# A change to a kernel

A Trainium2 kernel in Tile for eight cores. Each change is traced through the code before it is run; then its result is given, and at the end why.

## The inputs

From the reference program:

~~~python
D_MODEL = 2048
BATCH = 1
SEQ = 256
DEPTH = 1
GRID_W = 64
CTX_LEN = 256
N_HEADS_ATTN = 16
HEAD_DIM = 64
D_ATTN = N_HEADS_ATTN * HEAD_DIM
D_MIX = D_MODEL
D_CONV = D_MIX - D_ATTN
N_CONV_GROUPS = 16
CONV_WIDTH = 3
WIN_H = 8
WIN_W = 16
ROW_BLOCK = 2
D_FF = 5632
ROPE_BASE = 10000.0
EPS = 1e-6
N_MOD = 9
SPLITS = (D_ATTN, 2 * D_ATTN, 3 * D_ATTN, 3 * D_ATTN + D_CONV, 3 * D_ATTN + 2 * D_CONV)
D_IN = 3 * D_ATTN + 3 * D_CONV
kernel_name = "hybrid_na_shortconv_macaron_dit_layer"
_drawn_inputs = setup_float32
def setup_float32(seed: int = 0) -> dict:
    key = jax.random.key(0)
    ks = jax.random.split(key, 24)
    f32 = jnp.float32
    L, D = DEPTH, D_MODEL
    def nrm(k, shape, s):
        return jax.random.normal(k, shape, f32) * s
    def gain(k, shape):
        return 1.0 + 0.05 * jax.random.normal(k, shape, f32)
    return {
        "x": nrm(ks[0], (BATCH, SEQ, D), 1.0),
        "c": nrm(ks[1], (BATCH, D), 1.0),
        "ctx": nrm(ks[2], (BATCH, CTX_LEN, D), 1.0),
        "c_ctx": nrm(ks[3], (D,), 1.0),
        "w_ada": nrm(ks[4], (L, D, N_MOD * D), 0.5 * D ** -0.5),
        "b_ada": nrm(ks[5], (L, N_MOD * D), 0.02),
        "ff1_norm": gain(ks[6], (L, D)),
        "ff1_w_in": nrm(ks[7], (L, D, 2 * D_FF), D ** -0.5),
        "ff1_w_out": nrm(ks[8], (L, D_FF, D), D_FF ** -0.5),
        "mix_norm": gain(ks[9], (L, D)),
        "w_in": nrm(ks[10], (L, D, D_IN), D ** -0.5),
        "q_norm": gain(ks[11], (L, HEAD_DIM)),
        "k_norm": gain(ks[12], (L, HEAD_DIM)),
        "rpb": nrm(ks[13], (L, N_HEADS_ATTN, 2 * WIN_H - 1, 2 * WIN_W - 1), 0.1),
        "conv_w": nrm(ks[14], (L, CONV_WIDTH, D_CONV), CONV_WIDTH ** -0.5),
        "conv_b": nrm(ks[15], (L, D_CONV), 0.02),
        "out_norm_attn": gain(ks[16], (L, D_ATTN)),
        "out_norm_conv": gain(ks[17], (L, D_CONV)),
        "w_out": nrm(ks[18], (L, D_MIX, D), D_MIX ** -0.5),
        "ff2_norm": gain(ks[19], (L, D)),
        "ff2_w_in": nrm(ks[20], (L, D, 2 * D_FF), D ** -0.5),
        "ff2_w_out": nrm(ks[21], (L, D_FF, D), D_FF ** -0.5),
    }
def setup_float32(seed=0):
    import zlib
    import numpy as np
    out = dict(_drawn_inputs(seed))
    spreads = {}
    factors = {'ff1_norm': 7.116,
     'mix_norm': 2.911,
     'q_norm': 8.0,
     'k_norm': 8.0,
     'rpb': 40.716,
     'conv_b': 64.0,
     'out_norm_attn': 25.79,
     'out_norm_conv': 25.75,
     'ff2_norm': 8.0}
    for name, (base, spread) in spreads.items():
        noise = np.random.default_rng([zlib.crc32(name.encode()), seed]).standard_normal(out[name].shape)
        drawn = base * np.exp(spread * noise) if base else spread * noise
        out[name] = __import__('jax').numpy.asarray(drawn.astype(out[name].dtype))
    for name, factor in factors.items():
        out[name] = (out[name] * factor).astype(out[name].dtype)
    return out
def setup_inputs():
    return {k: jnp.asarray(v).astype(jnp.bfloat16) for k, v in setup_float32(0).items()}
~~~

## The kernel

This version passes the check below. Parts that the changes do not touch are left out, as marked.

~~~python
import numpy as np
import ml_dtypes
import concourse.bass as bass
import concourse.tile as tile
from concourse import mybir
BF = mybir.dt.bfloat16
F32 = mybir.dt.float32
F16 = mybir.dt.float16
HS = 2.0 ** -6
ALU = mybir.AluOpType
ACT = mybir.ActivationFunctionType
AX = mybir.AxisListType
GROUPS = [list(range(8))]
D = 2048
EPS = 1e-6
_ALL = ("core_a", "core_b", "hbm")
def input_shard_spec():
    return {
        "ff1_norm": (None, _ALL),
        "mix_norm": (None, _ALL),
        "ff2_norm": (None, _ALL),
        "rpb": (None, _ALL, None, None),
        "conv_w": (None, None, _ALL),
        "conv_b": (None, _ALL),
        "out_norm_attn": (None, _ALL),
        "out_norm_conv": (None, _ALL),
        "ff1_w_out": (None, _ALL, None),
    }
def _tables():
# ... lines 30 to 35 left out
    rope = np.stack([np.tile(cs.T, (2, 1)), np.tile(sn.T, (2, 1))], 1).astype(np.float32)
# ... lines 37 to 41 left out
    mask = np.tile(m, (2, 4))[::-1]
# ... lines 43 to 49 left out
def kernel(tc, ins, outs):
# ... lines 51 to 55 left out
    SYNC = mybir.DependencyInfo(mybir.DependencyClass.Sync, mybir.DependencyReason.DATA)
    pid = nc.sync.partition_id()
    ET = mybir.EngineType
# ... lines 59 to 64 left out
    ):
        def T(shape, dt=F32, name=None, tag=None, pool=ap, **kw):
            return pool.tile(shape, dt, name=name, tag=tag or name, **kw)
        nbank = [0]
        rot = list(range(8))
        def PS(shape, dt=F32, bank=None):
            b = rot[nbank[0] % len(rot)] if bank is None else bank
            nbank[0] += bank is None
            return pp.tile(shape, dt, name=f"bank{b}", tag=f"bank{b}")
        hist = []
        DEPTH = [4]
        def bulk(out, in_, depth=None, after=None):
            depth = depth or DEPTH[0]
            i = nc.sync.dma_start(out=out, in_=in_)
            if len(hist) >= depth:
                tc.add_manual_dep(i.ins, hist[-depth].ins.name, SYNC, reason="throttle")
            if after is not None:
                tc.add_manual_dep(i.ins, after.ins.name, SYNC, reason="throttle")
            hist.append(i)
            return i
# ... lines 85 to 101 left out
        ADA_SLOT = {1: "wq0", 0: "wq1", 2: "wm0", 4: "wm1", 3: "wm2", 5: "ada", 7: "wq0", 6: "wq1", 8: "wq2"}
        def load_ada(j, after=None):
            t = wp.tile([128, 16, 256], BF, name=f"ada{j}", tag=ADA_SLOT[j])
            for hf in range(2):
                bulk(t[:, hf * 8:(hf + 1) * 8, :], wada[:, hf * 8:(hf + 1) * 8, bass.ds(pid * 256 + j * 2048, 256)], after=after)
                after = None
            ada_sb[j] = t
        load_ada(1)
        for cc in range(2):
            nc.sync.dma_start(out=par[12 + 9 * cc:21 + 9 * cc, :], in_=bav[:, bass.ds(pid * 2 + cc, 1), :].rearrange("j c q -> j (c q)"))
        load_ada(0)
        for nm, r0, n in rows:
# ... lines 114 to 119 left out
        def load_ffin(v, nm, ks, ts, after=None):
            for k in ks:
                t = wp.tile([128, 2, 704], BF, name=f"{nm}{k}", tag=f"ffin{k}")
                bulk(t[:], v[:, k, :, bass.ds(pid * 704, 704)], after=after)
                after = None
                ts.append(t)
        w1 = []
        load_ffin(w1v, "w1_", range(4), w1)
        w1o = [wp.tile([128, 2, 2048], BF, name=f"w1o{i}", tag=f"wq{i}") for i in (2,)]
        nc.vector.memset(w1o[0][64:128, 1, :], 0.0)
# ... lines 130 to 141 left out
        def rsqrt(dst, src, scale, bias, shape, nm):
# ... lines 143 to 149 left out
            for off in (-3.0, -12.0):
                o = dst if off == -12.0 else y[:]
                if m <= 2:
                    for c in range(m):
                        nc.vector.scalar_tensor_tensor(t[:, c:c + 1], y[:, c:c + 1], y[:, c:c + 1], x[:, c:c + 1], ALU.mult, ALU.mult)
                else:
                    nc.vector.tensor_tensor(t[:], y[:], y[:], ALU.mult)
                    nc.vector.tensor_tensor(t[:], t[:], x[:], ALU.mult)
                nc.vector.scalar_tensor_tensor(o, t[:], off, y[:], ALU.add, ALU.mult)
        def norm_a(i, t, nm):
            ss = T([128, 1], F32, f"{nm}ss{i}")
            junk = T([128, 2048], BF, f"junk{nm}{i}", tag="snd0")
            nc.scalar.activation(junk[:], t[:], ACT.Square, accum_out=ss[:])
            rs = T([128, 1], F32, f"{nm}rs{i}")
            rsqrt(rs[:], ss[:], 1.0 / D, EPS, [128, 1], f"{nm}{i}")
            nc.vector.tensor_scalar(t[:].bitcast(F16), t[:], rs[:], None, ALU.mult)
        def norm_b(xT, i, t):
            t16 = t[:].bitcast(F16)
            for g in range(2):
                ps = PS([128, 8, 128], F16)
                for k in range(8):
                    kk = g * 8 + k
                    nc.tensor.transpose(ps[:, k, :], t16[:, kk * 128:(kk + 1) * 128], ident16[:])
                (nc.vector.tensor_copy if g else nc.scalar.copy)(xT[:, g * 8:(g + 1) * 8, i * 128:(i + 1) * 128], ps[:])
        xnT = T([128, 16, 256], F16, "xnT")
        cnT = T([128, 16, 256], F16, "cnT")
        norm_a(0, xt[0], "x")
        norm_a(1, xt[1], "x")
        norm_b(xnT, 0, xt[0])
        pps = PS([128, 32], BF)
        nc.tensor.transpose(pps[:, :30], par[:30, :], ident[:30, :30])
        pt = T([128, 32], F32, "pt", pool=cp)
        nc.vector.tensor_copy(pt[:, :30], pps[:, :30])
        pb1 = T([128, 18], F32, "pb1", pool=cp)
        nc.vector.tensor_scalar(pb1[:], pt[:, 12:30], 1.0, None, ALU.add)
        def ada_mm(j, bank=None):
            ps = PS([128, 2, 2], F32, bank)
            for h in range(2):
                for k in range(16):
                    nc.tensor.matmul(ps[:, h, :], lhsT=ada_sb[j][:, k, h * 128:(h + 1) * 128], rhs=csv[:, k, :], start=(k == 0), stop=(k == 15))
            return ps
        def bias2(j, b=None):
            src = (pt[:, 12:30] if b is None else b[:]).rearrange("p (c j) -> p j c", c=2)[:, j]
            return src.unsqueeze(2).to_broadcast([128, 2, 2])
        def ada_scale(j, grow, dst, mul=1.0, bank=None):
            ps = ada_mm(j, bank)
            t = T([128, 2, 2], F32, f"adat{j}")
            nc.vector.tensor_tensor(t[:], ps[:], bias2(j, pb1), ALU.add)
            g = pt[:, grow:grow + 2].unsqueeze(2).to_broadcast([128, 2, 2])
            if mul != 1.0:
                nc.vector.scalar_tensor_tensor(dst, t[:], float(mul), g, ALU.mult, ALU.mult)
            else:
                nc.vector.tensor_tensor(dst, t[:], g, ALU.mult)
        def ada_shift(j, dst, bank=None):
            ps = ada_mm(j, bank)
            nc.vector.tensor_tensor(dst, ps[:], bias2(j), ALU.add)
        def ada_gate(j, dst, mul):
            ps = ada_mm(j)
            nc.vector.tensor_tensor(dst, ps[:], bias2(j), ALU.add)
            if mul != 1.0:
                nc.vector.tensor_scalar(dst, dst, mul, None, ALU.mult)
        def ag(out, in_, pat, stream=None, extra=()):
            pairs = [(out, in_, pat)] + list(extra)
            with tc.collective(replica_groups=GROUPS, shared_outs=[o for o, _, _ in pairs], sems=1, stream=stream) as cc:
                (recv,) = cc.sems
                n = 0
                for o, i, p in pairs:
                    n += cc.remote_dma_broadcast_einops(o, i, remote_sem=recv, repeat=p, sizes={"a": 4, "p": 16} if "(a p)" in p else None)
                cc.wait_inc(recv, n, acquire=[o for o, _, _ in pairs])
        def ag2(out, in_, out2, in2, mid=None):
            with tc.collective(replica_groups=GROUPS, shared_outs=[out, out2], sems=2) as cc:
                r0, r1 = cc.sems
                n0 = cc.remote_dma_broadcast_einops(out, in_, remote_sem=r0, repeat="R p f -> S p R f")
                if mid:
                    mid()
                n1 = cc.remote_dma_broadcast_einops(out2, in2, remote_sem=r1, repeat="R p f -> S p R f")
                cc.wait_inc(r0, n0, acquire=[out])
                cc.wait_inc(r1, n1, acquire=[out2])
        def a2a(out, in_, stream=None):
            with tc.collective(replica_groups=GROUPS, shared_outs=[out], sems=1, stream=stream) as cc:
                (recv,) = cc.sems
                n = cc.remote_dma_broadcast_einops(out, in_, remote_sem=recv, rearrange="R p S f -> S p R f")
                cc.wait_inc(recv, n, acquire=[out])
        def keep_warm(n):
            ps = PS([128, 512], F32)
            for _ in range(n):
                nc.tensor.matmul(ps[:], lhsT=ident, rhs=cbf[:, 0:512], start=True, stop=True)
        m1s = T([128, 2, 4], F32, "m1s")
        m1 = T([128, 8, 2, 4], F32, "m1")
# ... lines 239 to 246 left out
        for j, nm in enumerate(("q_norm", "k_norm")):
# ... lines 248 to 251 left out
        for qt in range(2):
            for h in range(2):
                for a in range(2):
                    off = h * 465 + (7 - (2 * qt + 1 - a)) * 31 + 15 - 63
                    src = bass.AP(rp[:].tensor, off, [[1, 64], [31, 4], [1, 64]])
                    nc.gpsimd.dma_start(out=bias[a * 64:(a + 1) * 64, qt, h, :].rearrange("p (r c) -> p r c", r=4), in_=src)
        def modulate_k(dst, src, mods, k, v):
            g, b = mods[:, k // 2, k % 2, v:v + 1], mods[:, k // 2, k % 2, 2 + v:3 + v]
            if k % 2:
                return nc.scalar.activation(dst, src, ACT.Identity, bias=b, scale=g)
            return nc.vector.tensor_scalar(dst, src, g, b, ALU.mult, ALU.add)
        def lhs_in(w, k, f):
            c = f * 128 if f < 5 else (768 + (f - 5) * 128 if f < 10 else 640)
            return w[k][:].rearrange("p s c -> p (s c)")[:, c:c + 128]
        hx = xnT
        hidx = T([128, 6, 256], F16, "hidx")
        hidc = T([128, 6, 256], F16, "hidc")
        nc.vector.memset(hidx[64:128, 5, :], 0.0)
        nc.vector.memset(hidc[64:128, 5, :], 0.0)
        def silu_to(src, n, nm, p=128):
            t = T([128, n], F32, nm, tag={"s5x": "s50", "s5c": "s51"}.get(nm, nm))
            nc.scalar.activation(t[:p], src, ACT.Silu)
            return t
        def swiglu(dst, s, lo, hi):
            nc.vector.scalar_tensor_tensor(dst[0:64], lo, HS, s[0:64], ALU.mult, ALU.mult)
            if hi is not None:
                nc.vector.scalar_tensor_tensor(dst[64:128], hi, HS, s[64:128], ALU.mult, ALU.mult)
# ... lines 279 to 281 left out
        for k in range(16):
            i = modulate_k(hx[:, k, :], xnT[:, k, :], m1, k, 0)
            if k == 0:
                m1_here = i
        load_ffin(w1v, "w1_", range(4, 5), w1, after=m1_here)
        ct = [T([128, 2048], BF, f"ct{i}", tag=f"rcv{i}") for i in range(2)]
        bulk(ct[0][:], ins["ctx"][0, 0:128, :])
        load_ffin(w1v, "w1_", range(5, 8), w1)
        bulk(ct[1][:], ins["ctx"][0, 128:256, :])
        load_ffin(w1v, "w1_", range(8, 16), w1)
        xs = T([128, 2, 256], BF, "xs")
        csd = T([128, 2, 256], BF, "csd")
# ... lines 294 to 298 left out
        w1o = [wp.tile([128, 2, 2048], BF, name=f"w1o{i}", tag=f"wq{i}") for i in range(2)] + w1o
        for k in range(6):
            n = 128 if k < 5 else 64
            bulk(w1o[k // 2][:n, k % 2, :], ins["ff1_w_out"][0, k * 128:k * 128 + n, :])
        wo = wp.tile([128, 16, 256], BF, name="wo", tag="wo")
        wov = ins["w_out"][0].rearrange("(k p) c -> p k c", p=128)
        wmix = [wp.tile([128, 16, 2, 128], BF, name=f"wmix{i}", tag=f"wm{i}") for i in range(3)]
        wmv = ins["w_in"][0].rearrange("(k p) (s c) -> p k s c", p=128, s=6)
        for i in range(3):
            for k in range(0, 16, 4):
                for s in range(2):
                    bulk(wmix[i][:, k:k + 4, s, :], wmv[:, k:k + 4, 2 * i + s, bass.ds(pid * 128, 128)])
        DEPTH[0] = 2
        load_ada(5)
        for hf in range(2):
            bulk(wo[:, hf * 8:(hf + 1) * 8, :], wov[:, hf * 8:(hf + 1) * 8, bass.ds(pid * 256, 256)])
        for k in range(16):
            if k in (8, 12):
                i = (k - 8) // 4
                norm_a(i, ct[i], "c")
                norm_b(cnT, i, ct[i])
                if i == 1:
                    for kk in range(16):
                        modulate_k(cnT[:, kk, :], cnT[:, kk, :], m1, kk, 1)
            for i in range(5):
                nc.tensor.matmul(banks[i][:, 0:256], lhsT=lhs_in(w1, k, i), rhs=hx[:, k, :], start=(k == 0), stop=(k == 15), skip_group_check=True)
                nc.tensor.matmul(banks[i][:, 256:512], lhsT=lhs_in(w1, k, 5 + i), rhs=hx[:, k, :], start=False, stop=(k == 15), skip_group_check=True)
            nc.tensor.matmul(banks[5][:, 0:256], lhsT=lhs_in(w1, k, 10), rhs=hx[:, k, :], start=(k == 0), stop=(k == 15), skip_group_check=True)
        rot[:] = [6, 7, 5, 0, 1, 2, 3, 4]
        nbank[0] = 0
        prev = banks[5][64:128, 0:256]
        s5 = silu_to(banks[5][0:64, 0:256], 256, "s5x", 64)
        for i in range(5):
            s = silu_to(banks[i][:, 0:256], 256, f"sil{i % 2}")
            swiglu(hidx[:, i, :], s, prev, banks[i][0:64, 256:512])
            prev = banks[i][64:128, 256:512]
        swiglu(hidx[:, 5, :], s5, prev, None)
        hc = cnT
        class FFIn:
            def __init__(self, w, h, n, nm):
                self.w, self.h, self.n, self.nm = w, h, n, nm
                ps = PS([128, n], F32)
                for k in range(16):
                    nc.tensor.matmul(ps[:], lhsT=lhs_in(w, k, 10), rhs=h(k), start=(k == 0), stop=(k == 15))
                self.prev = ps[64:128, :]
                self.s5 = silu_to(ps[0:64, :], n, f"s5{nm}", 64)
            def pair(self, i, dst, dst5):
                n = self.n
                ps = PS([128, 2, n], F32)
                for s in range(2):
                    for k in range(16):
                        nc.tensor.matmul(ps[:, s, :], lhsT=lhs_in(self.w, k, 5 * s + i), rhs=self.h(k), start=(k == 0), stop=(k == 15))
                s = silu_to(ps[:, 0, :], n, f"sil{i % 2}")
                swiglu(dst, s, self.prev, ps[0:64, 1, :])
                self.prev = ps[64:128, 1, :]
                if i == 4:
                    swiglu(dst5, self.s5, self.prev, None)
        ffc = FFIn(w1, lambda k: hc[:, k, :], 256, "c")
        gate1 = T([128, 2, 2], F32, "gate1")
        g2 = T([128, 2, 2], F32, "g2")
        s2 = T([128, 2, 2], F32, "s2")
        for i in range(5):
            ffc.pair(i, hidc[:, i, :], hidc[:, 5, :])
            if i == 0:
                ada_gate(2, gate1[:], 0.5 / HS)
            elif i == 1:
                ada_scale(4, 2, g2[:], HS)
            elif i == 2:
                ada_shift(3, s2[:])
        w2 = []
        load_ffin(w2v, "w2_", range(6), w2)
        class FF2In:
            def __init__(self, w, h, n, nm):
                self.w, self.h, self.n, self.nm = w, h, n, nm
                ps = PS([128, n + 1], F32)
                for k in range(16):
                    nc.tensor.matmul(ps[:], lhsT=lhs_in(w, k, 10), rhs=h[:, k, 0:n + 1], start=(k == 0), stop=(k == 15))
                self.ps0 = ps
            def begin(self, rb):
                n, self.rb, ps = self.n, rb, self.ps0
                bi = T([128, 1], F32, f"ffb5{self.nm}")
                nc.scalar.copy(bi[:], ps[:, n:n + 1])
                t = T([128, n], F32, f"fft5{self.nm}", tag="cgs")
                nc.vector.tensor_tensor(t[:], ps[:, 0:n], rb, ALU.mult)
                self.prev = (t[64:128], bi[64:128])
                self.s5 = T([128, n], F32, f"s5{self.nm}", tag=f"s5{self.nm[-1]}")
                nc.scalar.activation(self.s5[0:64], t[0:64], ACT.Silu, bias=bi[0:64], scale=1.0)
            def pair(self, i):
                n = self.n
                ps = PS([128, 2, n + 1], F32)
                for s in range(2):
                    for k in range(16):
                        nc.tensor.matmul(ps[:, s, :], lhsT=lhs_in(self.w, k, 5 * s + i), rhs=self.h[:, k, 0:n + 1], start=(k == 0), stop=(k == 15))
                return ps
            def finish(self, i, ps, dst, dst5):
                n = self.n
                bi = T([128, 2], F32, f"ffb{i % 3}")
                nc.scalar.copy(bi[:], ps[:, :, n])
                t = T([128, 2, n], F32, f"fft{i % 3}", tag=("ta0", "tb0", "tc0")[i % 3])
                nc.vector.tensor_tensor(t[:], ps[:, :, 0:n], self.rb.unsqueeze(1).to_broadcast([128, 2, n]), ALU.mult)
                s = T([128, n], F32, f"sil{i % 3}h", tag=f"sil{i % 2}")
                nc.scalar.activation(s[:], t[:, 0, :], ACT.Silu, bias=bi[:, 0:1], scale=1.0)
                nc.vector.scalar_tensor_tensor(dst[0:64], self.prev[0], self.prev[1], s[0:64], ALU.add, ALU.mult)
                nc.vector.scalar_tensor_tensor(dst[64:128], t[0:64, 1, :], bi[0:64, 1:2], s[64:128], ALU.add, ALU.mult)
                self.prev = (t[64:128, 1, :], bi[64:128, 1:2])
                if i == 4:
                    nc.vector.scalar_tensor_tensor(dst5[0:64], self.prev[0], self.prev[1], self.s5[0:64], ALU.add, ALU.mult)
        def shard_T(src, nm):
            o = T([128, 2, 256], F32, nm)
            ps = PS([128, 2, 256], BF)
            for h in range(2):
                for t in range(2):
                    nc.tensor.transpose(ps[:, h, t * 128:(t + 1) * 128], src[:, t, h * 128:(h + 1) * 128], ident)
            nc.vector.tensor_copy(o[:], ps[:])
            return o
# ... lines 414 to 419 left out
        for nm, v in (("d", HS * HS * EPS), ("h", 64 * EPS), ("o", EPS)):
            eps[nm] = T([128, 1], F32, f"eps{nm}")
            nc.vector.memset(eps[nm][:], v)
        def ars(dst, src, scale, nm):
            nc.scalar.activation(dst, src, ACT.Abs_reciprocal_sqrt, bias=eps[nm][:], scale=scale)
        warm = T([128, 1], F32, "warm")
        ars(warm[:], ones[:, 0:1], 1.0, "o")
        xTs = shard_T(xs, "xTs")
        cTs = shard_T(csd, "cTs")
        tap2 = T([128, 2, 128], BF, "tap2", tag="xs")
        tap = [tap2[:, 0, :], tap2[:, 1, :], T([128, 128], BF, "tap")[:]]
        for i in range(3):
            nc.vector.tensor_scalar(tap[i], ident, pt[:, 8 + i:9 + i], None, ALU.mult)
        def ff1_out_part(hid, half, snd, Ss):
            for S in Ss:
                d = S * 2 + half
                ps = PS([128, 256], F32)
                for k in range(6):
                    nc.tensor.matmul(ps[:], lhsT=w1o[k // 2][:, k % 2, d * 128:(d + 1) * 128], rhs=hid[:, k, :], start=(k == 0), stop=(k == 5))
                i = (nc.vector.tensor_copy if S % 2 else nc.scalar.copy)(snd[:, S, :], ps[:])
            return i
        def resid(dst, rcv, base, gate, fill=()):
            fill = list(fill) + [lambda: None] * 3
            nc.vector.tensor_tensor(rcv[:, 0:4, :], rcv[:, 0:4, :], rcv[:, 4:8, :], ALU.add)
            fill[0]()
            nc.vector.tensor_tensor(rcv[:, 0:2, :], rcv[:, 0:2, :], rcv[:, 2:4, :], ALU.add)
            fill[1]()
            nc.vector.tensor_tensor(rcv[:, 0, :], rcv[:, 0, :], rcv[:, 1, :], ALU.add)
            nc.vector.scalar_tensor_tensor(dst, rcv[:, 0, :], gate, base, ALU.mult, ALU.add)
        def stats_col(dst, srcs, n, bank=None, copy=None):
            m = n // 128
            ps = PS([128, m], F32, bank)
            for t in range(m):
                for i, q in enumerate(srcs):
                    nc.tensor.matmul(ps[:, t:t + 1], lhsT=q[:, t * 128:(t + 1) * 128], rhs=ones[:, 0:1], start=(i == 0), stop=(i == len(srcs) - 1))
            return (copy or nc.vector.tensor_copy)(dst, ps[:])
        def rstd_cols(r8, m, nm):
            r = T([128, m], F32, f"rc{nm}")
            nc.vector.tensor_reduce(r[:], r8.rearrange("p r m -> p m r"), AX.X, ALU.add)
            rsqrt(r[:], r[:], HS * HS / D, HS * HS * EPS, [128, m], f"c{nm}")
            return r
        def diags(r, m, first=0):
            dg = [T([128, 128], F32, f"dg{first + j}") for j in range(m)]
            for j in range(m):
                nc.vector.tensor_scalar(dg[j][:], eyf[:], r[:, j:j + 1], None, ALU.mult)
            return dg
        def bcast_diags(dst, dg, bank=None):
            ps = PS([128, len(dg), 128], F32, bank)
            for j, d in enumerate(dg):
                nc.tensor.matmul(ps[:, j, :], lhsT=onesf[:], rhs=d[:], start=True, stop=True)
            nc.scalar.copy(dst, ps[:])
        def bcast_cols(dst, r, m, nm):
            bcast_diags(dst, diags(r, m))
        FT = {"x": "xnT", "c": "cnT", "f0": "tok0", "f1": "tok1"}
        class Share:
            def __init__(self, n, nm):
                self.n, self.nm, self.m = n, nm, n // 128
                self.xb = T([128, 2, n + 2], F16, f"xb{nm}")
                self.sq = T([128, 2, n], BF, f"sq{nm}", tag="hsqq" if nm == "f1" else "sq")
                self.full = T([128, 8, 2, n + 2], F16, f"full{nm}", tag=FT[nm])
                self.h = self.full[:].rearrange("p r h f -> p (r h) f")
                self.bufs()
            def shift(self, sh):
                nc.vector.tensor_copy(self.xb[:, :, self.n:self.n + 2], sh.unsqueeze(2).to_broadcast([128, 2, 2]))
            def half(self, h, x1, gm):
                i = nc.vector.tensor_scalar(self.xb[:, h, 0:self.n], x1, gm, None, ALU.mult)
                nc.scalar.activation(self.sq[:, h, :], x1, ACT.Square)
                return i
            def bufs(self):
                self.r8 = T([128, 8, self.m], F32, f"r8{self.nm}")
                self.col = T([128, self.m], F32, f"col{self.nm}")
            def stats(self, copy=None, bank=None):
                return stats_col(self.col[:], [self.sq[:, 0, :], self.sq[:, 1, :]], self.n, bank, copy=copy)
            def ap(self, h=None):
                if h is None:
                    return self.full[:].rearrange("p r h f -> p r (h f)"), self.xb[:].rearrange("p h f -> p (h f)")
                return self.full[:, :, h, :], self.xb[:, h, :]
            def rstd(self):
                return rstd_cols(self.r8[:], self.m, self.nm)
        for qt in range(2):
            nc.vector.tensor_tensor(bias[:, qt], bias[:, qt], mask.unsqueeze(1).to_broadcast([128, 2, 256]), ALU.add)
        GA = "R p f -> S p R f"
        A2 = "R p S f -> S p R f"
        x1 = xTs
        x1c = cTs
        shx = Share(256, "x")
        shx.shift(s2[:, :, 0])
        shc = Share(256, "c")
        shc.shift(s2[:, :, 1])
        rx = [T([128, 8, 256], F16, f"rcvx{h}", tag=f"rcv{h}") for h in range(2)]
        rc = [T([128, 8, 256], F16, f"rcvc{h}", tag=f"tok{h}") for h in range(2)]
        cx = tc.collective(replica_groups=GROUPS, sems=9,
                           shared_outs=[t[:] for t in rx + rc] + [shx.full[:], shx.r8[:], shc.full[:], shc.r8[:]])
        cc = cx.__enter__()
        sm = cc.sems
        LO, HI = range(4), range(4, 8)
        def send(hid, half, rcv, sem, mid={}):
            snd = T([128, 8, 256], F16, f"snd{half}")
            for S in range(8):
                ff1_out_part(hid, half, snd, range(S, S + 1))
                if S in mid:
                    mid[S]()
            return cc.remote_dma_broadcast_einops(rcv[half][:], snd[:], remote_sem=sem, rearrange=A2)
        def rows(gate, name, dt, tag=None, gtag="sil0"):
            gbc = T([128, 2, 128], F32, "gbc", tag=gtag)
            for h in range(2):
                nc.vector.tensor_copy(gbc[:, h, :], gate[:, h, 0:1].to_broadcast([128, 128]))
            def fin():
                gps = PS([128, 256], F32)
                for h in range(2):
                    nc.tensor.matmul(gps[:, h * 128:(h + 1) * 128], lhsT=gbc[:, h, :], rhs=eyf[:], start=True, stop=True)
                o = T([128, 256], dt, name, tag=tag)
                nc.scalar.copy(o[:], gps[:])
                return o
            return fin
        gate2 = T([128, 2, 2], F32, "gate2")
        n = send(hidx, 0, rx, sm[0])
        cc.wait_inc(sm[0], n, acquire=[rx[0][:]])
        grow = []
        def gate_wo(q):
            nc.vector.tensor_tensor(wo[:, q * 4:q * 4 + 4, :], wo[:, q * 4:q * 4 + 4, :], grow[0][:].unsqueeze(1).to_broadcast([128, 4, 256]), ALU.mult)
        n = send(hidx, 1, rx, sm[1], {3: lambda: ada_gate(5, gate2[:], 1.0), 5: lambda: grow.append(rows(gate2, "grow", F16)), 7: lambda: grow.insert(0, grow[0]())})
        resid(x1[:, 0, :], rx[0], xTs[:, 0, :], gate1[:, 0, 0:1])
        shx.half(0, x1[:, 0, :], g2[:, 0, 0:1])
        cc.wait_inc(sm[1], n, acquire=[rx[1][:]])
        def x_res():
            resid(x1[:, 1, :], rx[1], xTs[:, 1, :], gate1[:, 1, 0:1])
            shx.half(1, x1[:, 1, :], g2[:, 1, 0:1])
            o, i = shx.ap()
            return cc.remote_dma_broadcast_einops(o, i, remote_sem=sm[2], repeat=GA)
        nx = []
        nc0 = send(hidc, 0, rc, sm[4], {0: lambda: gate_wo(0), 1: lambda: gate_wo(1), 3: lambda: nx.append(x_res()),
                                        5: lambda: gate_wo(2), 6: lambda: gate_wo(3)})
        hmx = shx.h
        snd = T([128, 8, 256], F16, "snd1")
        ff1_out_part(hidc, 1, snd, range(1))
        shx.stats()
        nx.append(cc.remote_dma_broadcast_einops(shx.r8[:], shx.col[:], remote_sem=sm[3], repeat=GA))
        cc.wait_inc(sm[2], nx[0], acquire=[shx.full[:]])
        cc.wait_inc(sm[3], nx[1], acquire=[shx.r8[:]])
        snd_last = ff1_out_part(hidc, 1, snd, range(1, 8))
        nc1 = cc.remote_dma_broadcast_einops(rc[1][:], snd[:], remote_sem=sm[5], rearrange=A2)
        cc.wait_inc(sm[4], nc0, acquire=[rc[0][:]])
        def core_sum(r8, m, nm):
            r = T([128, m], F32, f"cs{nm}")
            last[0] = nc.vector.tensor_reduce(r[:], r8.rearrange("p r m -> p m r"), AX.X, ALU.add)
            return r
        last = [None]
        rcx = core_sum(shx.r8[:], 2, "x")
        ars(rcx[:], rcx[:], HS * HS / D, "d")
        qT = T([128, 256], F16, "qT")
        kT = T([128, 512], F16, "kT")
        vv = T([128, 4, 128], BF, "vv")
        rbx = T([128, 256], F32, "rbx")
        def proj(s, h, ks=range(16), ps=None, bank=None):
            ks = list(ks)
            ps = PS([128, 257], F32, bank) if ps is None else ps
            for k in ks:
                nc.tensor.matmul(ps[:], lhsT=wmix[s // 2][:, k, s % 2, :], rhs=h[:, k, 0:257], start=(k == 0), stop=(k == 15))
            return ps
        def scaled(ps, rb, nm, tag):
            b = T([128, 1], F32, f"b{nm}")
            if nm == "c1":
                nc.vector.tensor_scalar(b[:], ps[:, 256:257], HS, None, ALU.mult)
            else:
                (nc.vector.tensor_copy if nm in ("vc", "c0", "c2") else nc.scalar.copy)(b[:], ps[:, 256:257])
            t = T([128, 256], F32, f"t{nm}", tag=tag)
            nc.vector.tensor_tensor(t[:], ps[:, 0:256], rb, ALU.mult)
            return t, b
        def head_a(ps, rb, j, nm, tag, dt):
            t, b = scaled(ps, rb, nm, tag)
            sq = T([128, 256], BF, f"hsq{nm}")
            nc.scalar.activation(sq[:], t[:], ACT.Square, bias=b[:], scale=1.0)
            g = T([128, 256], dt, f"hg{nm}")
            nc.vector.tensor_scalar(g[:], t[:], b[:], qg[:, j:j + 1], ALU.add, ALU.mult)
            return g, sq
        def head_ss(sq, bank):
            ps = PS([128, 256], F32, bank)
            nc.tensor.matmul(ps[:], lhsT=blk, rhs=sq[:], start=True, stop=True)
            return ps
        def head_sqrt(ps, nm, tag):
            r = T([128, 256], F32, f"hr{nm}", tag=tag)
            ars(r[:], ps[:], 1.0, "h")
            return r
        def head_rot_mm(g, bank):
            ps = PS([128, 256], F32, bank)
            nc.tensor.matmul(ps[:], lhsT=perm16[:], rhs=g[:], start=True, stop=True)
            return ps
        def rot_a(g, ta):
            t1 = T([128, 256], F16, "rot1", tag=ta)
            nc.vector.tensor_tensor(t1[:], g[:], rope[:, 0, :], ALU.mult)
            return t1
        def rot_b(pr, tb):
            t2 = T([128, 256], F16, "rot2", tag=tb)
            nc.vector.tensor_tensor(t2[:], pr[:], rope[:, 1, :], ALU.mult)
            return t2
        def v_T(ps, rb, nm, tag, t0):
            t, b = scaled(ps, rb, nm, tag)
            vb = T([128, 256], BF, f"vb{nm}")
            if nm == "vc":
                nc.vector.tensor_scalar(vb[:], t[:], b[:], None, ALU.add)
            else:
                nc.scalar.activation(vb[:], t[:], ACT.Identity, bias=b[:], scale=1.0)
            def fin(bank):
                pv = PS([128, 2, 128], BF, bank)
                for tt in range(2):
                    nc.tensor.transpose(pv[:, tt, :], vb[:, tt * 128:(tt + 1) * 128], ident)
                return lambda: nc.scalar.copy(vv[:, t0:t0 + 2, :], pv[:])
            return fin
        BB = [rot[(nbank[0] + i) % 8] for i in range(8)]
# ... lines 630 to 632 left out
        def dgj(j):
            return lambda: nc.vector.tensor_scalar(dgx[j][:], eyf[:], rcx[:, j:j + 1], None, ALU.mult)
        resid(x1c[:, 0, :], rc[0], cTs[:, 0, :], gate1[:, 0, 1:2], [dgj(0), dgj(1)])
        shc.half(0, x1c[:, 0, :], g2[:, 0, 1:2])
        o, i = shc.ap(0)
        nh0 = cc.remote_dma_broadcast_einops(o, i, remote_sem=sm[6], repeat=GA)
        cc.wait_inc(sm[5], nc1, acquire=[rc[1][:]])
        kp = proj(1, hmx, range(8), bank=BB[1])
        bcast_diags(rbx[:].rearrange("p (a b) -> p a b", a=2), dgx, BB[2])
        proj(1, hmx, range(8, 16), kp)
        resid(x1c[:, 1, :], rc[1], cTs[:, 1, :], gate1[:, 1, 1:2])
        shc.half(1, x1c[:, 1, :], g2[:, 1, 1:2])
        o, i = shc.ap(1)
        nh1 = cc.remote_dma_broadcast_einops(o, i, remote_sem=sm[7], repeat=GA)
        vp = proj(2, hmx, range(10), bank=BB[3])
        here = shc.stats(nc.scalar.copy, BB[2])
        proj(2, hmx, range(10, 16), vp)
        n2 = cc.remote_dma_broadcast_einops(shc.r8[:], shc.col[:], remote_sem=sm[8], repeat=GA)
        cc.wait_inc(sm[6], nh0, acquire=[shc.full[:]])
        cc.wait_inc(sm[7], nh1, acquire=[shc.full[:]])
        cc.wait_inc(sm[8], n2, acquire=[shc.r8[:]])
        cx.__exit__(None, None, None)
        load_ffin(w2v, "w2_", range(7, 8), w2, after=here)
        load_ada(7)
        load_ada(6)
        DEPTH[0] = 3
        load_ffin(w2v, "w2_", range(8, 16), w2)
        DEPTH[0] = 2
        load_ada(8)
        w2o = [wp.tile([128, 2, 8, 256], BF, name=f"w2o{i}", tag=f"wq{i}") for i in range(3)]
        w2l = wp.tile([128, 4, 256], BF, name="w2l", tag="w2l")
        w2ov = ins["ff2_w_out"][0].rearrange("(r f) c -> f r c", r=8)
        hmc = shc.h
        gq, sqq = head_a(qp, rbx[:], 0, "q", "ta0", F16)
        gk, sqk = head_a(kp, rbx[:], 1, "k", "ta1", F16)
# ... lines 668 to 676 left out
        t2q, t2k = rot_b(prq, "cgs"), rot_b(prk, "ta1")
        rcc = core_sum(shc.r8[:], 2, "c")
        ars(rcc[:], rcc[:], HS * HS / D, "d")
        rk = head_sqrt(ssk, "k", "tc1")
# ... lines 681 to 695 left out
        UNITS = [(qt, h) for qt in range(2) for h in range(2)]
        SB = [BB[2], BB[5], BB[6], BB[7]]
        scb = {u: PS([128, 512], F32, SB[i]) for i, u in enumerate(UNITS)}
        def qk(u, lo):
            qt, h = u
            hp = slice(h * 64, (h + 1) * 64)
            ks = slice(lo * 256, (lo + 1) * 256)
            nc.tensor.matmul(scb[u][:, ks], lhsT=qT[hp, qt * 128:(qt + 1) * 128], rhs=kT[hp, ks], start=False, stop=True, skip_group_check=True)
        mx = T([128, 2, 4], F32, "mx")
        nm = T([128, 4], F32, "nm")
        def lmax(i):
            nc.vector.tensor_reduce(mx[:, 0, i:i + 1], scb[UNITS[i]][:, 0:256], AX.X, ALU.max, negate=True)
        for i, u in enumerate(UNITS):
            nc.tensor.matmul(scb[u][:, 0:256], lhsT=anti, rhs=bias[:, u[0], u[1], :], start=True, stop=False, skip_group_check=True)
            qk(u, 0)
            if i == 1:
# ... lines 712 to 725 left out
        def soft_a(u):
            qt, h = u
            i = qt * 2 + h
            nc.vector.tensor_reduce(mx[:, 1, i:i + 1], scb[u][:, 256:512], AX.X, ALU.max, negate=True)
            nc.vector.tensor_tensor(nm[:, i:i + 1], mx[:, 0, i:i + 1], mx[:, 1, i:i + 1], ALU.min)
            nc.scalar.activation(prt[qt][:, h, :], scb[u][:], ACT.Exp, bias=nm[:, i:i + 1], accum_out=sums[:, i:i + 1])
        def soft_b(u):
            qt, h = u
            i = qt * 2 + h
            nc.vector.reciprocal(sums[:, i:i + 1], sums[:, i:i + 1])
            dgs[u] = T([128, 128], F16, f"sdg{i}")
            nc.vector.tensor_scalar(dgs[u][:], ident16[:], sums[:, i:i + 1], None, ALU.mult)
        def soft_c(u):
            qt, h = u
            ps = PS([128, 4, 128], F32, SB[qt * 2 + h])
            for kt in range(4):
                nc.tensor.matmul(ps[:, kt, :], lhsT=prt[qt][:, h, kt * 128:(kt + 1) * 128], rhs=dgs[u][:], start=True, stop=True)
            pT = T([128, 4, 128], F16, f"pT{qt}{h}", tag={(0, 0): "tb1", (1, 0): "rbc"}.get(u))
            return pT, ps
        def soft_d(u, pT):
            (nc.vector.tensor_copy if u[1] else nc.scalar.copy)(pT[0][:], pT[1][:])
            return pT[0]
# ... lines 748 to 770 left out
        xb = [T([128, 2, 130], F16, f"xbf{t}") for t in range(2)]
        fcol = [T([128, 1], F32, f"colf{t}") for t in range(2)]
        cx = tc.collective(replica_groups=GROUPS, shared_outs=[cvf[:], c8[:]] + [t[:] for t in af + a8 + ff + f8], sems=5)
        cc = cx.__enter__()
        sm = cc.sems
        def gather(pairs, sem):
            return sum(cc.remote_dma_broadcast_einops(o, i, remote_sem=sem, repeat=GA) for o, i in pairs)
# ... lines 778 to 825 left out
        for t in range(2):
            cc.wait_inc(sm[t], na[t], acquire=[af[t][:], a8[t][:]])
        def w_out_mm(s, src, tok, ps, rs=range(8)):
            for r in rs:
                nc.tensor.matmul(ps[:], lhsT=src[:, r, tok], rhs=wo[:, s * 8 + r, :], start=(r == 0), stop=(r == 7))
            return ps
        def rcol(r8, m, nm):
            r = core_sum(r8[:], m, nm)
            ars(r[:], r[:], 1.0 / 1024, "o")
            return r
        x2tok = x1tok
        def x2_a(t, bank):
            pa = w_out_mm(0, af[t], slice(0, 128), PS([128, 256], F32, bank))
            ra = rcol(a8[t], 1, f"a{t}")
            nc.vector.scalar_tensor_tensor(x2tok[t][:], pa[:], ra[:, 0:1], x1tok[t][:], ALU.mult, ALU.add)
        def x2_c(t, pc):
            nc.vector.scalar_tensor_tensor(x2tok[t][:], pc[:], rcs[:, t:t + 1], x2tok[t][:], ALU.mult, ALU.add)
        def x2_b(t, bank):
            px = PS([128, 2, 128], F32, bank)
            for h in range(2):
                nc.tensor.transpose(px[:, h, :], x2tok[t][:, h * 128:(h + 1) * 128], eyf[:])
            for h in range(2):
                done = nc.vector.tensor_scalar(xb[t][:, h, 0:128], px[:, h, :], g3[:, h, 0:1], None, ALU.mult)
            n = gather([(ff[t][:].rearrange("p r h f -> p r (h f)"), xb[t][:].rearrange("p h f -> p (h f)"))], sm[3 + t])
            junk = T([128, 256], BF, f"jf{t}", tag="csq")
            nc.scalar.activation(junk[:], x2tok[t][:], ACT.Square, accum_out=fcol[t][:])
            nf.append(n + gather([(f8[t][:], fcol[t][:])], sm[3 + t]))
            return done
        nf = []
# ... lines 855 to 857 left out
        for t in range(2):
            nc.vector.tensor_copy(xb[t][:, :, 128:130], s3[:, :, 0].unsqueeze(2).to_broadcast([128, 2, 2]))
        cc.wait_inc(sm[2], ncv, acquire=[cvf[:], c8[:]])
        rcs = rcol(c8, 2, "cv")
        pcs = [PS([128, 256], F32, SB[2 + t]) for t in range(2)]
# ... lines 863 to 871 left out
        ada_gate(8, gate3[:], 0.5)
        for t in range(2):
            cc.wait_inc(sm[3 + t], nf[t], acquire=[ff[t][:], f8[t][:]])
        cx.__exit__(None, None, None)
        nc.scalar.activation(warm[:], g3[:, 0, 0:1], ACT.Silu)
        for k in range(5):
            bulk(w2o[k // 2][:, k % 2], w2ov[k * 128:(k + 1) * 128, :, bass.ds(pid * 256, 256)], after=xb_done if k == 0 else None)
        for r in range(8):
            bulk(w2l[r * 16:(r + 1) * 16], ins["ff2_w_out"][0, r * 704 + 640:(r + 1) * 704, :].rearrange("(a p) c -> p a c", p=16)[:, :, bass.ds(pid * 256, 256)])
        hid2, lo2 = [], []
        grows = rows(gate3, "gtok", F32, "yc", "rbx")
        rb2 = [T([128, 128], F32, f"rb2{t}") for t in range(2)]
        for t in range(2):
            hs = T([128, 5, 128], BF, f"hs{t}", tag=("hidx", "hidc")[t])
            ls = T([64, 128], BF, f"ls{t}")
            hf_ = [T([128, 8, 3, 128], BF, f"hfa{t}", tag=("xnT", "cnT")[t]), T([128, 8, 2, 128], BF, f"hfb{t}", tag=f"snd{t}")]
            lf = T([128, 4, 128], BF, f"lf{t}", tag=("sq", "csd")[t])
            ff2 = FF2In(w2, ff[t][:].rearrange("p r h f -> p (r h) f"), 128, f"f{t}")
            held = []
            for i in range(5):
                held.append((i, ff2.pair(i)))
                if i == 0 and t == 0:
                    continue
                if i == 1 - t:
                    if t == 0:
                        dgf = [diags(rstd_cols(f8[tt][:], 1, f"f{tt}"), 1, tt) for tt in range(2)]
                        bcast_diags(rb2[0][:].unsqueeze(1), dgf[0])
                    ff2.begin(rb2[t][:])
                for j, ps in held:
                    ff2.finish(j, ps, hs[:, j, :], ls)
                held = []
                if i == 2:
                    ag(hf_[0][:].rearrange("p r a f -> p r (a f)"), hs[:, 0:3, :].rearrange("p a f -> p (a f)"), "R p f -> S p R f")
                if i == 3 and t == 0:
                    bcast_diags(rb2[1][:].unsqueeze(1), dgf[1])
                if i == 4 and t == 0:
                    gtok = grows()
            ag(hf_[1][:].rearrange("p r a f -> p r (a f)"), hs[:, 3:5, :].rearrange("p a f -> p (a f)"), "R p f -> S p R f",
               extra=[(lf[:], ls[:], "R (a p) f -> S (R p) a f")])
            hid2.append(hf_)
            lo2.append(lf)
        for t in range(2):
            ps = PS([128, 256], F32)
            seq = [(hid2[t][0][:, r, a, :], w2o[a // 2][:, a % 2, r, :]) for a in range(3) for r in range(8)]
            seq += [(hid2[t][1][:, r, a, :], w2o[(3 + a) // 2][:, (3 + a) % 2, r, :]) for a in range(2) for r in range(8)]
            seq += [(lo2[t][:, a, :], w2l[:, a, :]) for a in range(4)]
            for i, (l, r) in enumerate(seq):
                nc.tensor.matmul(ps[:], lhsT=l, rhs=r, start=(i == 0), stop=(i == len(seq) - 1))
            ot = T([128, 256], F32, f"ot{t}", tag=f"ta{t}")
            nc.vector.tensor_tensor(ot[:], ps[:], gtok[:], ALU.mult)
            ob = T([128, 256], BF, f"ob{t}")
            nc.vector.tensor_tensor(ob[:], ot[:], x2tok[t][:], ALU.add)
            of = T([128, 8, 256], BF, f"of{t}", tag=f"rcv{t}")
            ag(of[:], ob[:], "R p f -> S p R f")
            nc.sync.dma_start(out=outs[0][0, t * 128:(t + 1) * 128, :], in_=of[:].rearrange("p r f -> p (r f)"))
~~~

## The check

Each version is built for the chip and then run in the instruction-level simulator with its race detector on. The run must end, and the outputs must be finite and agree with the reference within bounds. A version can fail by a data race, a semaphore race, a deadlock, NaN or inf, wrong values, a read of memory that it has not written, or a refusal by the build. The simulator fills memory that was never written with NaN and refuses most reads of bytes that still belong to an earlier tile. Tile gives a tile its slot at its first write; tiles of one tag take their slots in the order in which the code first writes them, while other ready work may be reordered; a deadlock over slots is found when the kernel is built.

## Change 1, to the kernel above

~~~diff
--- before.py
+++ after.py
@@ -476,8 +476,12 @@
                 self.n, self.nm, self.m = n, nm, n // 128
                 self.xb = T([128, 2, n + 2], F16, f"xb{nm}")
                 self.sq = T([128, 2, n], BF, f"sq{nm}", tag="hsqq" if nm == "f1" else "sq")
-                self.full = T([128, 8, 2, n + 2], F16, f"full{nm}", tag=FT[nm])
-                self.h = self.full[:].rearrange("p r h f -> p (r h) f")
+                if nm == "c":
+                    self.hf = [T([128, 8, n + 2], F16, f"full{nm}{h}", tag=("cnT", "rcv1")[h]) for h in range(2)]
+                    self.h = lambda k: self.hf[k % 2][:, k // 2, :]
+                else:
+                    self.full = T([128, 8, 2, n + 2], F16, f"full{nm}", tag=FT[nm])
+                    self.h = lambda k: self.full[:, k // 2, k % 2, :]
                 self.bufs()
             def shift(self, sh):
                 nc.vector.tensor_copy(self.xb[:, :, self.n:self.n + 2], sh.unsqueeze(2).to_broadcast([128, 2, 2]))
@@ -493,7 +497,7 @@
             def ap(self, h=None):
                 if h is None:
                     return self.full[:].rearrange("p r h f -> p r (h f)"), self.xb[:].rearrange("p h f -> p (h f)")
-                return self.full[:, :, h, :], self.xb[:, h, :]
+                return self.hf[h][:], self.xb[:, h, :]
             def rstd(self):
                 return rstd_cols(self.r8[:], self.m, self.nm)
         for qt in range(2):
@@ -509,7 +513,7 @@
         rx = [T([128, 8, 256], F16, f"rcvx{h}", tag=f"rcv{h}") for h in range(2)]
         rc = [T([128, 8, 256], F16, f"rcvc{h}", tag=f"tok{h}") for h in range(2)]
         cx = tc.collective(replica_groups=GROUPS, sems=9,
-                           shared_outs=[t[:] for t in rx + rc] + [shx.full[:], shx.r8[:], shc.full[:], shc.r8[:]])
+                           shared_outs=[t[:] for t in rx + rc] + [shx.full[:], shx.r8[:], shc.hf[0][:], shc.hf[1][:], shc.r8[:]])
         cc = cx.__enter__()
         sm = cc.sems
         LO, HI = range(4), range(4, 8)
@@ -572,10 +576,10 @@
         vv = T([128, 4, 128], BF, "vv")
         rbx = T([128, 256], F32, "rbx")
         def proj(s, h, ks=range(16), ps=None, bank=None):
-            ks = list(ks)
+            ks, ks0 = list(ks), 0
             ps = PS([128, 257], F32, bank) if ps is None else ps
             for k in ks:
-                nc.tensor.matmul(ps[:], lhsT=wmix[s // 2][:, k, s % 2, :], rhs=h[:, k, 0:257], start=(k == 0), stop=(k == 15))
+                nc.tensor.matmul(ps[:], lhsT=wmix[s // 2][:, k, s % 2, :], rhs=h(k)[:, 0:257], start=(k == ks0), stop=(k == 15))
             return ps
         def scaled(ps, rb, nm, tag):
             b = T([128, 1], F32, f"b{nm}")
@@ -648,8 +652,8 @@
         here = shc.stats(nc.scalar.copy, BB[2])
         proj(2, hmx, range(10, 16), vp)
         n2 = cc.remote_dma_broadcast_einops(shc.r8[:], shc.col[:], remote_sem=sm[8], repeat=GA)
-        cc.wait_inc(sm[6], nh0, acquire=[shc.full[:]])
-        cc.wait_inc(sm[7], nh1, acquire=[shc.full[:]])
+        cc.wait_inc(sm[6], nh0, acquire=[shc.hf[0][:]])
+        cc.wait_inc(sm[7], nh1, acquire=[shc.hf[1][:]])
         cc.wait_inc(sm[8], n2, acquire=[shc.r8[:]])
         cx.__exit__(None, None, None)
         load_ffin(w2v, "w2_", range(7, 8), w2, after=here)
~~~

### Trace

1. The diff, hunk by hunk.
 - `Share.__init__`: for `"c"` the single `full` [128, 8, 2, 258] F16 under tag `cnT` becomes two tiles `hf[0]`, `hf[1]` of [128, 8, 258] F16, under tags `cnT` and `rcv1`. `h` becomes a function of k for both shares.
 - `ap(h)`: the half form returns `self.hf[h][:]` instead of `self.full[:, :, h, :]`.
 - `tc.collective`: `shared_outs` now lists `shc.hf[0][:]`, `shc.hf[1][:]` in place of `shc.full[:]`.
 - `proj`: `rhs=h(k)[:, 0:257]`, and `start=(k == ks0)` with `ks0 = 0`.
 - The waits on `sm[6]` and `sm[7]` acquire one half each.

2. Index map of `h`. Before, `h[:, k, :]` came from "p (r h) f", so k = r*2 + h. Now k=0 gives hf[0][:, 0], k=1 gives hf[1][:, 0], k=7 gives hf[1][:, 3], k=15 gives hf[1][:, 7]. These are r = k // 2 and h = k % 2, the same blocks. For `"x"`, `full[:, k // 2, k % 2, :]` is also the same block. Slicing `[:, 0:257]` leaves a [128, 257] moving operand with unit step, in SBUF, 257 columns, below the 512 limit of one bank. The map is exact.

3. Does `proj` still start its accumulation once? `kp = proj(1, hmx, range(8), bank=BB[1])` runs k = 0..7 with start at k=0; then `proj(1, hmx, range(8, 16), kp)` runs 8..15 with `ks0 = 0`, so no start occurs, and stop falls at 15. `vp` runs 0..9 then 10..15, likewise. Had `ks0` been `ks[0]`, the second call would have restarted the group; the line `ks, ks0 = list(ks), 0` keeps it equal to the old test.

4. Callers of the changed names. `hmx = shx.h` and `hmc = shc.h` go to `proj`; calls with `hmc` lie in left-out lines, which the diff does not alter. `FF2In` indexes `h[:, k, 0:n + 1]`, but it receives `ff[t][:].rearrange(...)`, not a `Share.h`. `shx.ap()` takes the `h is None` branch and uses `full`, which `"x"` still has. `shc.ap(0)` and `shc.ap(1)` use `hf`, which `"c"` has. No printed line names `shc.full` any more. No missing attribute shows.

5. Broadcast shapes. For `"R p f -> S p R f"` the source is `xb[:, h, :]`, [128, 258], and the destination `hf[h][:]` is [128, 8, 258]: R = 8, f = 258. The halves go out under `sm[6]` and `sm[7]`, with counts `nh0` and `nh1`, each met by its own wait. The shift columns 256 and 257 of `xb` are filled by `shc.shift` before, so column 256 of each half is the one used as bias. No semaphore is shared by the two.

6. Space. `rcv1` held `ct1` (2048 × 2 = 4096 bytes) and `rcvx1` (8 × 256 × 2 = 4096); with `hf[1]` its maximum becomes 8 × 258 × 2 = 4128, so 32 more per partition. `cnT` held 8256 for `fullc`; now its largest printed tile is the original `cnT`, 16 × 256 × 2 = 8192, so 64 fewer. The net is −32 bytes before padding. Space does not stand out as a risk.

7. Slot `cnT`. `hf[0]` follows the local tile `cnT`, read by `ffc` matmuls through `hc = cnT`. All those matmuls stand before `cx = tc.collective(...)`, and no instruction of the collective is needed to finish them. So the slot frees ahead of the entry, as for the larger tile it replaces.

8. Slot `rcv1`. Its printed tiles now are `ct1`, then `rcvx1` = `rx[1]`, then `hf[1]`, then `of1`. Two of them, `rx[1]` and `hf[1]`, are in the one list: `shared_outs=[t[:] for t in rx + rc] + [..., shc.hf[1][:], ...]`. Before the change the list used tags `rcv0`, `rcv1`, `tok0`, `tok1`, `xnT`, `cnT` and the `r8` tags, each once. The `bufs` of the pool `ap` is among the left-out lines 59 to 64; the pairing of tags such as `rcv{i}`, `tok{h}` and `snd{half}` by hand suggests one slot per tag.

9. What does listing a tile in `shared_outs` demand? Peers write into those bytes, so each core must tell peers that the buffers are free before any peer sends. The collective is entered once, by `cx.__enter__()`, with the whole list, and no printed call offers a later announcement for one buffer: inside stand only broadcasts and `wait_inc`. So entry must hold every listed tile in its slot, `rx[1]` and `hf[1]` together.

10. When can `rx[1]` leave slot `rcv1`? Its release depends on all its accessors. Among these are `cc.wait_inc(sm[1], n, acquire=[rx[1][:]])` and `resid(x1[:, 1, :], rx[1], ...)` in `x_res`, called at S = 3 of the third `send`. Both lie inside the collective. The wait on `sm[1]` needs the peers' second send, and that needs their ready buffers, hence the entry.

11. The cycle on one core: the entry needs `hf[1]` in `rcv1`; `hf[1]` needs `rx[1]` released; that release needs `resid` on `rx[1]`; `resid` needs the wait on `sm[1]`; that wait comes after the entry. With one slot, nothing breaks it, and reordering of ready work does not help because none of the links is ready.

12. Could the slot instead be taken only at the wait that acquires `hf[1]`? Then reuse in time would be considered: a peer's `hf[1]` send needs `shc.half(1, ...)`, hence its own `rc[1]`, filled by every core's `sm[5]` send. Those sends stand in code after `x_res()`, whose broadcast needs `shx.half(1, ...)`, hence the reads of `rx[1]`. But the `sm[5]` data come from `ff1_out_part(hidc, 1, ...)`, which does not depend on `resid`. The protocol data order would be at best indirect. This alternative also disagrees with `shared_outs` being handed over at entry, so it stays the lesser reading.

13. Remaining places. `resid(x1c[:, 1, :], rc[1], ...)` uses tag `tok1`, untouched. `of1` takes `rcv1` much later, after the `hmc` projections. `rcv0` has no new tile. `cc.wait_inc(sm[7], nh1, acquire=[shc.hf[1][:]])` names the right half. Each of these stays consistent.

14. Weighing: indices, shapes, PSUM starts and semaphore counts all agree. The fault is two tiles of tag `rcv1` in the `shared_outs` of one collective, where the first can be released only by work inside that collective. On every schedule the entry waits for a slot that its own body must free, so the build is expected to find a deadlock over slots. A race on `rcv1` would be the outcome only if entry did not claim the slot; a pass would need more than one slot in the left-out pool line or a later claim.

Verdict before the run: it deadlocks (chance of passing: 10 in 100).

### Result

The version deadlocked.

~~~text
concourse.bass_interp.DeadlockException: Deadlock detected!
Tile rcvx1_1101 (needed by I-1104, InstRemoteDMABroadcastHostgenTriggerAnt from kernel.py::517) is waiting for a slot of tag 'rcv1' of pool 'act' (bufs=1).
Tile bank2_1367 (needed by I-1368, InstMatmult from kernel.py::438) is waiting for a slot of tag 'bank2' (without tag= or offset=, a tile's tag is its name) of pool 'ps' (bufs=1); all of that tag's slots are held by bank2_1290.
If the tiles on a line above must be live at the same time, raise bufs= for their tag or give some of them another tag.
Core 0, ins I-1105, InstRegisterAlu from kernel.py::517 deadlocked waiting for instruction I-1104, InstRemoteDMABroadcastHostgenTriggerAnt from kernel.py::517 to start in instruction I-1105
Core 0, ins I-1172, InstRemoteDMABroadcastHostgenTriggerAnt from kernel.py::526 deadlocked waiting for instruction I-1104, InstRemoteDMABroadcastHostgenTriggerAnt from kernel.py::517 to complete in instruction I-1172
Core 0, ins I-1172, InstRemoteDMABroadcastHostgenTriggerAnt from kernel.py::526 deadlocked waiting for instruction I-1105, InstRegisterAlu from kernel.py::517 to start in instruction I-1172
Core 0, ins I-1173, InstRemoteWaitInc from kernel.py::541 deadlocked waiting for instruction I-1172, InstRemoteDMABroadcastHostgenTriggerAnt from kernel.py::526 to complete in instruction I-1173
Core 0, ins I-1173, InstRemoteWaitInc from kernel.py::541 deadlocked waiting for instruction I-1104, InstRemoteDMABroadcastHostgenTriggerAnt from kernel.py::517 to start in instruction I-1173
Core 0, ins I-1281, InstRemoteDMABroadcastHostgenTriggerAnt from kernel.py::526 deadlocked waiting for instruction I-1173, InstRemoteWaitInc from kernel.py::541 to start in instruction I-1281
Core 0, ins I-1282, InstTensorTensor from kernel.py::443 deadlocked waiting for instruction I-1173, InstRemoteWaitInc from kernel.py::541 to complete in instruction I-1282
Core 0, ins I-1283, InstTensorTensor from kernel.py::445 deadlocked waiting for instr
~~~

## Trying a fix

Steps 8 to 11 found it: tile rcvx1_1101, needed by I-1104 at line 517 (the entry), waits for `rcv1` with bufs=1, while hf[1] is due there too. The bank2 line looks downstream. A repair must hold both halves outside `rcv1`; tag `cnT` is already known to fit 8256 bytes.

~~~diff
--- before.py
+++ after.py
@@ -478,5 +478,6 @@
                 self.sq = T([128, 2, n], BF, f"sq{nm}", tag="hsqq" if nm == "f1" else "sq")
                 if nm == "c":
-                    self.hf = [T([128, 8, n + 2], F16, f"full{nm}{h}", tag=("cnT", "rcv1")[h]) for h in range(2)]
+                    self.full = T([128, 2, 8, n + 2], F16, f"full{nm}", tag=FT[nm])
+                    self.hf = [self.full[:, h] for h in range(2)]
                     self.h = lambda k: self.hf[k % 2][:, k // 2, :]
                 else:
@@ -514,5 +515,5 @@
         rc = [T([128, 8, 256], F16, f"rcvc{h}", tag=f"tok{h}") for h in range(2)]
         cx = tc.collective(replica_groups=GROUPS, sems=9,
-                           shared_outs=[t[:] for t in rx + rc] + [shx.full[:], shx.r8[:], shc.hf[0][:], shc.hf[1][:], shc.r8[:]])
+                           shared_outs=[t[:] for t in rx + rc] + [shx.full[:], shx.r8[:], shc.full[:], shc.r8[:]])
         cc = cx.__enter__()
         sm = cc.sems
~~~

One tile of 2 × 8 × 258 × 2 = 8256 bytes returns to `cnT`, as in the passing kernel, and `rcv1` holds only `rx[1]` at entry. Each half stays a contiguous block with its own semaphore and acquire. The new risk is that the waits acquire slices of a shared tile; the halves are disjoint and every projection block is covered, so a pass is likely. Chance of passing: 88 in 100.

The patched version passed the check.

The run confirms that `hf[1]` outside `rcv1` ends the deadlock and that acquires of two slices of one tile pass; the patched version was not run on a chip. The patch cures the fault and keeps separate contiguous halves and waits, giving up only separate tiles. "A repair must hold both halves outside `rcv1`" is too strong: `hf[0]` was already outside it, and giving `rx[1]` another tag instead would also keep the two tiles apart. That was not tried.

## Why change 1 failed

The rule comes from the code and the message: tiles of one tag share the pool's slots, and the entry of a collective needs every SBUF tile of its `shared_outs` in a slot at once. With one slot per tag, no two tiles of that list may share a tag. Before the change, one `full` tile under `cnT` kept the tags in the list distinct.

On a chip. The build stops while the instructions are being ordered, so no program exists and nothing reaches a chip.

The trace in hindsight. The outcome and its cause were right; the shared tag in step 8 and the claim at entry in step 9 decided it. Step 11 is false in direction: "`hf[1]` needs `rx[1]` released"; the message shows `rcvx1_1101` as the tile left waiting. Step 8's order, "then `rcvx1` = `rx[1]`, then `hf[1]`", likely fails the same way, and step 10's release of `rx[1]` is likely not the blocking link. Step 14 repeats the direction with "the first can be released only by work inside that collective"; if `hf[1]` holds the slot, as is likely, its reads through `hmc` stand after `cx.__exit__(None, None, None)`, so the body of the collective alone would not free it. The one-slot guess in step 8, which rested on left-out lines, is settled by `bufs=1`. The later-claim doubt in step 12 is answered as well: the message shows a listed tile needed at the entry, and the patched version, with `hf[1]` out of `rcv1`, no longer deadlocks.

To carry over. When a buffer listed in a collective's `shared_outs` moves to another pool tag, compare its tag with that of every other tile in the same list: with `bufs=1`, two SBUF tiles of one tag in one pool cannot both be held at entry.
